# A change to a kernel

A Trainium2 kernel in Tile. Each change is traced through the code before it is run; then its result is given, and at the end why.

## The inputs

From the reference program:

~~~python
D_MODEL = 1024
BATCH = 1
SEQ = 512
DEPTH = 2
CTX_LEN = 256
GRID_W = 64
N_MOD = 6
RMS_EPS = 1e-6
NEG_INF = -1e30
D_POOL = D_MODEL // 2
POOL_WINDOWS = (2, 4, 8, 16)
D_POOL_GROUP = D_POOL // len(POOL_WINDOWS)
NA_HEAD_DIM = 64
D_NA = D_MODEL - D_POOL
NA_HEADS = D_NA // NA_HEAD_DIM
WIN_R = 8
WIN_C = 16
D_IN_EVEN = D_POOL + 3 * D_NA
RW_HEAD = 64
RW_HEADS = D_MODEL // RW_HEAD
DECAY_LORA = 64
AAA_LORA = 64
GATE_LORA = 128
GN_EPS = 64e-5
D_FF = 4 * D_MODEL
DEPTH_2 = 1
MLA_HEADS = 8
MLA_NOPE = 64
MLA_ROPE = 32
MLA_V = 64
MLA_Q_LORA = 512
MLA_KV_LORA = 256
DIL_HEADS = 8
DIL_HEAD_DIM = 64
DIL_PATTERNS = ((128, 1), (512, 4), (2048, 16))
DIL_WIDTH = DIL_HEADS * DIL_HEAD_DIM
MIX_WIDTH = MLA_HEADS * MLA_V + DIL_WIDTH
IN_COLS = MLA_Q_LORA + MLA_KV_LORA + MLA_ROPE + 3 * DIL_WIDTH
D_FF_2 = 2816
CONV_WIDTH = 3
ROPE_THETA = 10000.0
EPS = 1e-6
Q_BLOCK = 128
NEG_INF_2 = -1e30
_drawn_inputs = setup_inputs
def setup_inputs(seed=0):
    out = dict(first_inputs(seed))
    for name, value in second_inputs(seed + 1).items():
        if name != "x":
            out[name + "_2"] = value
    return out
def setup_inputs(seed=0):
    import zlib
    import numpy as np
    out = dict(_drawn_inputs(seed))
    spreads = {}
    factors = {'ev_rpb': 8.0,
     'rw_w1': 8.0,
     'rw_w2': 8.0,
     'rw_a0': 4.463,
     'rw_a1': 5.624,
     'rw_a2': 5.61,
     'rw_kk': 3.672,
     'rw_lnb': 8.0,
     'b_ada_2': 3.474,
     'g_mix_norm_2': 8.0,
     'g_q_lat_2': 8.0,
     'g_kv_lat_2': 8.0,
     'g_mla_q_nope_2': 8.0,
     'g_mla_q_pe_2': 8.0,
     'g_mla_k_nope_2': 8.0,
     'g_mla_k_pe_2': 8.0,
     'g_dil_q_2': 8.0,
     'g_dil_k_2': 8.0,
     'g_ffn_norm_2': 4.488,
     'b_conv_2': 8.0}
    for name, (base, spread) in spreads.items():
        noise = np.random.default_rng([zlib.crc32(name.encode()), seed]).standard_normal(out[name].shape)
        drawn = base * np.exp(spread * noise) if base else spread * noise
        out[name] = jnp.asarray(drawn.astype(out[name].dtype))
    for name, factor in factors.items():
        out[name] = (out[name] * factor).astype(out[name].dtype)
    return out
~~~

## The kernel

This version passes the check below. Parts that the changes do not touch are left out, as marked.

~~~python
import itertools
import math
from contextlib import ExitStack
import numpy as np
import concourse.bass as bass
import concourse.tile as tile
from concourse import mybir
F32 = mybir.dt.float32
F32R = mybir.dt.float32r
BF16 = mybir.dt.bfloat16
I32 = mybir.dt.int32
AF = mybir.ActivationFunctionType
ALU = mybir.AluOpType
AX = mybir.AxisListType
PSUM = bass.MemoryType.PSUM
DRAM = bass.MemoryType.DRAM
NX, NC_, D = 512, 256, 1024
NT = NX + NC_
NEG = -1e30
WSTART = (0, 8, 24, 32)
CH = 64
def _units(w, kb, cw):
    k, m = w.shape
    assert k == kb * 128 and m % cw == 0
    a = w.reshape(kb, 128, m // cw, cw).transpose(2, 1, 0, 3)
    return np.ascontiguousarray(a).reshape(m // cw, 128, kb * cw)
def _ada_units(w):
    a = w.reshape(2, 4, 128, 24, 256).transpose(3, 0, 2, 1, 4)
    return np.ascontiguousarray(a).reshape(24, 2, 128, 1024)
def _colv(v):
    return np.ascontiguousarray(np.asarray(v, np.float32).reshape(-1, 128).T)
COLS = {}
# ... lines 33 to 46 left out
NCOLS = _cols_layout()
CST = {}
def _consts():
# ... lines 50 to 67 left out
        tt = np.arange(64)
# ... lines 69 to 80 left out
    blk = np.concatenate([strict, incl], 1)
    parts["mscan"] = np.concatenate([blk, blk], 0)
    parts["mdiag"] = np.tile(strict[:32, :32], (4, 1))
# ... lines 84 to 110 left out
CST_ARR = _consts()
# ... lines 112 to 130 left out
    def put(name, arr):
        o, n = COLS[name]
        assert arr.shape == (128, n), (name, arr.shape)
        cols[:, o:o + n] = arr
# ... lines 135 to 209 left out
class Split:
    def __init__(self, pool, groups, tag="h", kb=8):
        self.t = {}
        for g, v, n, o in groups:
            self.t[g] = [pool.tile([128, kb, n], F32R, name=f"{tag}_{g}{p}", tag=f"{tag}_{g}{p}") for p in ("hi", "lo")]
    def tok(self, part, g):
        return self.t[g[0]][part][:, :, g[3] % NX:g[3] % NX + g[2]]
    def __call__(self, k, g):
        return [self.t[g[0]][p][:, k, g[3] % NX:g[3] % NX + g[2]] for p in (0, 1)]
class Prog:
    def __init__(self, tc, ins, out, dbg=None, stages=(0, 1, 2)):
        self.tc, self.nc, self.i, self.out, self.dbg = tc, tc.nc, ins, out, dbg
        self.stages = stages
        self.side = None
    def tap(self, name, ap):
        if self.dbg is not None and name in self.dbg:
            self.nc.sync.dma_start(self.dbg[name], ap)
    def col(self, name, j=0, n=1):
        o, k = COLS[name]
        return self.cols[:, o + j:o + j + n]
    def cst(self, name):
        o, n = CST[name]
        return self.cstt[:, o:o + n]
    def pt(self, tag, shape=(128, 512)):
        return self.psp[tag].tile(list(shape), F32, name=tag, tag=tag)
    def wload(self, src, n, queue=None):
        raw = self.wrp.tile([128, 2048], F32, name="wr", tag="wr")
        (queue or self.nc.sync).dma_start(raw[:, :n], src)
        return raw
    def wsplit(self, src, n=2048, eng=None):
        nc = self.nc
        raw = self.wload(src, n)
        hi = self.wsp.tile([128, 2048], F32R, name="wh", tag="wh")
        lo = self.wsp.tile([128, 2048], F32R, name="wl", tag="wl")
        nc.scalar.copy(hi[:, :n], raw[:, :n])
        (eng or nc.vector).tensor_tensor(lo[:, :n], raw[:, :n], hi[:, :n], ALU.subtract)
        return hi, lo
    def mm3(self, out, lhs, rhs, first=True, last=True):
        mm = self.nc.tensor.matmul
        mm(out, lhs[0], rhs[0], start=first, stop=False)
        mm(out, lhs[0], rhs[1], start=False, stop=False)
        return mm(out, lhs[1], rhs[0], start=False, stop=last)
    def split_sb(self, hi, lo, src):
        self.nc.scalar.copy(hi, src)
        self.nc.vector.tensor_tensor(lo, src, hi, ALU.subtract)
    def rsqrt_small(self, v, n, g=""):
        nc = self.nc
        r = self.small.tile([128, n], F32, name="rs_r", tag=f"rs_r{g}")
        t = self.small.tile([128, n], F32, name="rs_t", tag=f"rs_t{g}")
        nc.scalar.activation(t, v, AF.Sqrt)
        nc.vector.reciprocal(r, t)
        nc.vector.tensor_tensor(t, r, r, ALU.mult)
        nc.vector.tensor_tensor(t, t, v, ALU.mult)
        nc.vector.tensor_scalar(t, t, -0.5, 1.5, ALU.mult, ALU.add)
        nc.vector.tensor_tensor(r, r, t, ALU.mult)
        return r
    def bcast(self, r, n, bc=None, ng=1, rb=None):
        nc = self.nc
        nt = n // 128
        rb = rb or self.tmp.tile([128, 4, 128], F32, name="rb", tag="t")
        nc.vector.tensor_copy(rb[:, :nt, :].rearrange("p t (g k) -> p t g k", g=ng),
                              r.rearrange("p (t g) -> p t g", g=ng).unsqueeze(3).to_broadcast([128, nt, ng, 128 // ng]))
        bc = self.pt("st") if bc is None else bc
        for tt in range(nt):
            nc.tensor.matmul(bc[:, tt * 128:(tt + 1) * 128], rb[:, tt, :], self.cst("ident"), start=True, stop=True)
        return bc
    def norms(self):
        self.bp = self.tc.alloc_tile_pool(name=self.uniq("bp"), bufs=3, side="right")
    def uniq(self, name):
        self.nuniq = getattr(self, "nuniq", 0) + 1
        return f"{name}{self.nuniq}"
    def gt(self, g, tag="t", bufs=None):
        return self.bp.tile([128, 256], F32, name=tag, tag=f"{tag}{g}", bufs=bufs)
    def rms_bc(self, blocks, g, eps=1e-6):
        nc = self.nc
        ps = self.pt(f"s{g}")
# ... lines 286 to 291 left out
        for tt in range(2):
            nc.tensor.transpose(ps[:, 256 + tt * 128:384 + tt * 128], acc[:, tt * 128:(tt + 1) * 128], self.cst("ident"))
        v = self.small.tile([128, 2], F32, name="rms_v", tag=f"rms_v{g}")
# ... lines 295 to 297 left out
        return self.bcast(r, 256, ps, rb=self.gt(g).rearrange("p (t k) -> p t k", t=2))
    def modulate(self, blocks, g, bc, acol, scol, hi, lo, f32=None):
        nc = self.nc
        for i, b in enumerate(blocks):
# ... lines 302 to 310 left out
            nc.vector.scalar_tensor_tensor(lo[:, i, :], t, scol(i), hi[:, i, :], ALU.add, ALU.subtract)
    def residual(self, xs, ys, g, bc, gcol):
        nc = self.nc
        for i, (x, y) in enumerate(zip(xs, ys)):
            t = self.gt(g)
            nc.vector.scalar_tensor_tensor(t, y, gcol(i), bc[:, :256], ALU.mult, ALU.mult)
            nc.vector.tensor_tensor(x, x, t, ALU.add)
    def ada_vec(self, wname, bname, vecs, cgs, mod):
# ... lines 319 to 321 left out
        for cg in cgs:
            acc = [self.adap.tile([128, 256], F32, name=f"acc{v}", tag=f"acc{v}", bufs=self.ada_bufs) for v in range(nv)]
            for kq in range(4):
                raw = self.adap.tile([128, 2, 256], F32, name="adaw", tag="adaw", bufs=2)
# ... lines 326 to 338 left out
    def ada_step(self, acc, w, s, first, dve):
# ... lines 340 to 347 left out
        else:
            t = self.adap.tile([128, 256], F32, name="adat", tag="adat", bufs=3)
            nc.scalar.activation(t, w, AF.Copy, scale=s)
            nc.gpsimd.tensor_tensor(acc, acc, t, ALU.add)
    def ada_pool(self, bufs):
        self.ada_bufs = bufs
        self.adap = self.tc.alloc_tile_pool(name=self.uniq("adap"), bufs=2, side="right")
    def ada_sum(self, cg, acc, bname, mod):
        nc = self.nc
        nv = len(acc)
        ps = self.pt(self.adatag)
        for v in range(nv):
            for m in range(2):
                nc.tensor.transpose(ps[:, (m * nv + v) * 128:(m * nv + v + 1) * 128], acc[v][:, m * 128:(m + 1) * 128], self.cst("ident"))
        t = self.small.tile([128, 4], F32, name="ada_t", tag="ada_t")
        nc.vector.tensor_reduce(t[:, :2 * nv], ps[:, :256 * nv].rearrange("p (a b) -> p a b", b=128), AX.X, ALU.add)
        self.ada_bias(t, cg, nv, bname, mod)
    def ada_bias(self, ps, cg, nv, bname, mod):
        self.nc.vector.tensor_tensor(
            mod[:, cg * 2:(cg + 1) * 2, :], ps[:, :2 * nv].rearrange("p (a b) -> p a b", b=nv),
            self.col(bname, cg * 2, 2).unsqueeze(2).to_broadcast([128, 2, nv]), ALU.add)
    def pump(self, bi):
        if self.side is not None:
            with self.tc.issue_after(bi.ins):
                if next(self.side, 0) == 0:
                    self.side = None
    def drain(self):
        if self.side is not None:
            for _ in self.side:
                pass
            self.side = None
    def ada_first(self, act, mod):
# ... lines 380 to 385 left out
        for cg in range(8):
            if cg == 3:
                self.load_x()
            raws.append(room[cg] if cg < 6 else self.wrp.tile([128, 2048], F32, name="wr", tag="wr"))
            nc.sync.dma_start(raws[-1].rearrange("p (h c) -> p h c", h=2), self.i["ada0"][cg].rearrange("h p c -> p h c"))
        nc.sync.dma_start(self.x, self.i["xT"])
        sums = {}
        for cg in range(8):
# ... lines 394 to 404 left out
            acc = [self.adap.tile([128, 256], F32, name="acc", tag=f"acc{cg}{v}", bufs=1) for v in range(2)]
# ... lines 406 to 410 left out
    def run(self):
        tc, nc = self.tc, self.nc
        with ExitStack() as ctx:
            E = ctx.enter_context
            self.const = E(tc.tile_pool(name="const", bufs=1))
            self.small = E(tc.tile_pool(name="small", bufs=3))
# ... lines 417 to 420 left out
            self.dram = E(tc.tile_pool(name="dram", bufs=1, space=DRAM))
            self.cols = c.tile([128, NCOLS], F32, name="cols")
            nc.sync.dma_start(self.cols, self.i["cols"])
            self.cstt = c.tile([128, 128 + 4 + 6 + 64], F32, name="cst")
            nc.gpsimd.dma_start(self.cstt, self.i["cst"][:, :202])
            self.silu = c.tile([128, 3, 8], F32, name="silu")
            nc.scalar.activation(self.silu, self.cols[:, 0:24].rearrange("p (v k) -> p v k", v=3), AF.Silu)
            self.mod = [c.tile([128, 48, 2], F32, name="mod0"), c.tile([128, 48, 2], F32, name="mod1"),
                        c.tile([128, 48, 1], F32, name="mod2")]
# ... lines 430 to 432 left out
    def load_x(self):
        self.xp = self.tc.alloc_tile_pool(name=self.uniq("xp"), bufs=1, side="right")
        self.x = self.xp.tile([128, 8, NX], F32, name="x")
        self.ctx = self.xp.tile([128, 8, NC_], F32, name="ctx")
        self.nc.sync.dma_start(self.ctx, self.i["cT"])
    def psum(self, **bufs):
        for p in reversed(list(self.psp.values())):
            p.release()
        self.psp = {t: self.tc.alloc_tile_pool(name="ps_" + t, bufs=b, space=PSUM) for t, b in bufs.items()}
    def wpools(self, ctx, nr=2, ns=2):
        self.wrp = ctx.enter_context(self.tc.tile_pool(name="wrp", bufs=nr))
        if ns:
            self.wsp = ctx.enter_context(self.tc.tile_pool(name="wsp", bufs=ns))
    def vecs01(self):
        return self.silu[:, 0:2, :].rearrange("p v k -> p k v")
    def groups(self):
        return (("c", 1, NC_, NX), ("x", 0, NX, 0))
    def halves(self, groups):
        return tuple((g, v, 256, o + h) for g, v, n, o in groups for h in range(0, n, 256))
    def stream(self, g):
        _, v, n, o = g
        return [self.ctx[:, i, :] if v else self.x[:, i, o:o + n] for i in range(8)]
    def pair_order(self, a, fine):
        first, rest = fine[0], fine[1:]
        if len(fine) == 2:
            return [(a, fine[0]), (a + 1, fine[0]), (a, fine[1]), (a + 1, fine[1])]
        return [(a, first), (a + 1, first)] + [(u, g) for u in (a, a + 1) for g in rest]
    def ngcol(self, layer, i):
        return lambda j: self.col("ng", (layer * 4 + i) * 8 + j)
    def make_cols(self, layer, gname, part, idx, add1):
        nc = self.nc
        mod = self.mod[layer]
        nv = mod.shape[2]
        t = self.const.tile([128, 8, nv], F32, name=f"mc{layer}_{part}_{idx}")
        g = gname.unsqueeze(2).to_broadcast([128, 8, nv])
        m = mod[:, part * 8:(part + 1) * 8, :]
        if add1:
            nc.vector.scalar_tensor_tensor(t, m, 1.0, g, ALU.add, ALU.mult)
        else:
            nc.vector.tensor_tensor(t, m, g, ALU.mult)
        return t
    def layer0(self):
        tc, nc = self.tc, self.nc
        with ExitStack() as ctx:
            E = ctx.enter_context
            self.wpools(ctx)
            act = E(tc.tile_pool(name="l0act", bufs=1))
            ap = tc.alloc_tile_pool(name="l0att", bufs=1)
            kv = tc.alloc_tile_pool(name="l0kv", bufs=1)
# ... lines 482 to 498 left out
            yp = tc.alloc_tile_pool(name="l0y", bufs=1, side="right")
            y = yp.tile([128, 8, NT], F32, name="y", tag="y")
# ... lines 501 to 521 left out
        def finish(g):
            gi, v = fine.index(g), g[1]
            if g[0] not in h:
                h[g[0]] = Split(act, [q for q in groups if q[0] == g[0]])
            hs = h[g[0]]
            self.modulate(self.stream(g), gi, bcs.pop(g), lambda i: A2[:, i, v:v + 1],
                          lambda i: self.mod[layer][:, 24 + i, v:v + 1], hs.tok(0, g), hs.tok(1, g))
# ... lines 529 to 548 left out
    def mlp(self, layer, h, y, groups):
# ... lines 550 to 555 left out
        with ExitStack() as ctx:
            hp = ctx.enter_context(tc.tile_pool(name="hid", bufs=3))
            tp = ctx.enter_context(tc.tile_pool(name="hidt", bufs=2))
            fine = self.halves(groups)
            for j in range(8):
                fs = [[hp.tile([128, 2, nt], F32R, name=f) for f in ("fh", "fl")] for u in range(2)]
                w = {}
                for u, g in self.pair_order(0, fine) if j == 0 else [(u, g) for u in range(2) for g in groups]:
# ... lines 564 to 566 left out
                    for m in range(2):
# ... lines 568 to 573 left out
                        r = tp.tile([128, 512], F32, name="relu")
# ... lines 575 to 606 left out
    def even_mixer(self, act, ap, kv, h):
        tc, nc = self.tc, self.nc
        vd = self.dram.tile([NX, 512], F32, name="v_rows")
        ahl = [ap.tile([128, 4, NT], F32R, name=n) for n in ("a_hi", "a_lo")]
        qP = kv.tile([128, 4, NT], F32, name="qP")
        kT = kv.tile([128, 4, NT], F32, name="kT")
        vctx = kv.tile([128, 2, 512], F32, name="vctx")
        groups = self.groups()
        def cols(ps, w, m, g):
            _, v, n, o = g
            for k in range(8):
                s = slice(k * 256 + m * 128, k * 256 + (m + 1) * 128)
                bi = self.mm3(ps[:, :n], (w[0][:, s], w[1][:, s]), h(k, g), k == 0, k == 7)
            return bi
# ... lines 621 to 634 left out
        with ExitStack() as ctx:
            E = ctx.enter_context
            p1 = E(tc.tile_pool(name="ev1", bufs=2))
            p2 = E(tc.tile_pool(name="ev2", bufs=2))
            pp = E(tc.tile_pool(name="ev", bufs=1))
            po = pp.tile([128, 4, NT], F32, name="po")
            poolw = pp.tile([128, 512], F32, name="poolw", bufs=1)
            nc.gpsimd.dma_start(poolw, self.i["poolw"])
            for u in (6, 7):
                w = self.wsplit(self.i["evin"][u])
                c0 = (u - 6) * 256
                for tt in range(6):
# ... lines 647 to 653 left out
                    if tt < 4:
                        vs = p1.tile([128, 256], F32, name="vs", tag="psum_w")
# ... lines 656 to 675 left out
            def pooling():
                for u in (0, 1):
                    w = self.wsplit(self.i["evin"][u])
                    for m in range(2):
                        pss = [self.pt("mm") for g in groups]
                        for k in range(8):
                            s = slice(k * 256 + m * 128, k * 256 + (m + 1) * 128)
                            for ps, g in zip(pss, groups):
                                self.mm3(ps[:, :g[2]], (w[0][:, s], w[1][:, s]), h(k, g), k == 0, k == 7)
                            yield
                        for ps, g in zip(pss, groups):
                            self.pool_group(p1, u * 2 + m, ps, g[2], g[3], poolw, po)
# ... lines 688 to 702 left out
    def pool_group(self, p2, gi, ps, n, o, poolw, po):
        nc = self.nc
        W = n + 16
        up = p2.tile([128, NX + 16], F32, name="up", tag="up", bufs=1)
# ... lines 707 to 710 left out
        for i in range(gi + 1):
            nxt = p2.tile([128, NX + 16], F32, name="psum_w", tag="psum_w")
# ... lines 713 to 716 left out
        t = p2.tile([128, NX + 16], F32, name="pool_t", tag="psum_w")
# ... lines 718 to 722 left out
        ps = self.pt("st")
        nc.tensor.matmul(ps[:, :n], poolw[:, gi * 128:(gi + 1) * 128], t[:, :n], start=True, stop=True)
        nc.scalar.activation(po[:, gi, o:o + n], ps[:, :n], AF.Copy, scale=self.col("psc", gi))
    def attend(self, p2, qt, b, qP, kT, vd, vctx, chi, clo):
        nc = self.nc
        O = self.pt("st")
        if b is not None:
            ws = WSTART[b]
            vwin = p2.tile([128, 2, 512], F32, name="vwin", tag="vwin")
            for r in range(8):
                nc.sync.dma_start(vwin[(r % 4) * 32:(r % 4) * 32 + 32, r // 4, :], vd[r * 64 + ws:r * 64 + ws + 32, :])
        for hb in range(4):
            if b is not None:
                nab = p2.tile([128, 2, 256], F32, name="nab", tag="nab")
                nc.sync.dma_start(nab, self.i["nab"][b][:, hb * 512:(hb + 1) * 512].rearrange("p (h k) -> p h k", h=2))
            es = []
            for hh in range(2):
                r = slice(hh * 64, hh * 64 + 64)
                S = self.pt("a")
                e = p2.tile([128, 512], F32, name="e", tag="e", bufs=3)
                m = p2.tile([128, 4], F32, name="m", tag="m", bufs=4)
# ... lines 744 to 776 left out
    def pv(self, pool, out, es, vs):
# ... lines 778 to 780 left out
        for e in es:
# ... lines 782 to 784 left out
            pT = pool.tile([128, 512], F32, name="pT", tag="pT", bufs=3)
# ... lines 786 to 791 left out
    def layer1(self, bcs):
        tc, nc = self.tc, self.nc
        dt = lambda n, shape: self.dram.tile(shape, F32, name=n)
        self.b0, self.b1 = dt("b0", [16, 128, NT]), dt("b1", [16, 128, NT])
# ... lines 796 to 800 left out
        with ExitStack() as ctx:
            E = ctx.enter_context
            with ExitStack() as ctx2:
                self.wpools(ctx2)
                A1 = self.make_cols(1, self.col("ng", 32, 8), 1, 0, True)
                self.features(ctx2, A1, bcs)
                nc.sync.dma_start(xd, self.x)
                self.xp.release()
            self.psum(a=3, f=1, b0=1, b1=1, y=2)
            with ExitStack() as ctx2:
                self.scan(ctx2)
            self.psum(mm=4, s0=1, s1=1, s2=1, b=1)
            self.adatag = "b"
        self.xp = tc.alloc_tile_pool(name="xp", bufs=1)
        self.x = self.xp.tile([128, 8, NX], F32, name="x")
        nc.sync.dma_start(self.x, xd)
        gr = (("x", 0, NX, 0),)
        with ExitStack() as ctx:
            E = ctx.enter_context
            self.wpools(ctx)
            self.norms()
            act = E(tc.tile_pool(name="l1act", bufs=1))
            zp = E(tc.tile_pool(name="l1z", bufs=3))
            cat = Split(act, gr, "cat")
            y = act.tile([128, 8, NX], F32, name="y")
            for i in range(8):
                z = zp.tile([128, NX], F32, name="z")
# ... lines 828 to 836 left out
    def features(self, ctx, A1, bcs):
        tc, nc = self.tc, self.nc
        E = ctx.enter_context
        hp = E(tc.tile_pool(name="l1h", bufs=1))
        hx, hc = hp.tile([128, 8, NX + 2], F32, name="hx"), hp.tile([128, 8, NC_ + 2], F32, name="hc")
        xx, xc = hp.tile([128, 8, NX], F32, name="xx"), hp.tile([128, 8, NC_], F32, name="xc")
# ... lines 843 to 859 left out
        self.psum(mm=4, st=3, a=1)
        self.tmp = E(tc.tile_pool(name="tmp", bufs=3))
        hp = E(tc.tile_pool(name="l1m", bufs=1))
        p2 = E(tc.tile_pool(name="l1f", bufs=2))
        def mix(j, groups):
            hi = hp.tile([128, 8, NT], F32R, name="mixh", tag="mixh")
            lo = hp.tile([128, 8, NT], F32R, name="mixl", tag="mixl")
            for i in range(8):
                for g, v, n, o in groups:
                    h, d = (hc, xc) if g == "c" else (hx, xx)
                    t = self.tmp.tile([128, 512], F32, name="mix_t", tag="t")
                    nc.vector.scalar_tensor_tensor(t[:, :n], d[:, i, :], self.col("mu", j * 8 + i), h[:, i, 1:n + 1], ALU.mult, ALU.add)
                    self.split_sb(hi[:, i, o:o + n], lo[:, i, o:o + n], t[:, :n])
            return hi, lo
        both, xo = self.groups(), (("x", 0, NX, 0),)
        def lora(j, u, groups, evac):
            hi, lo = mix(j, groups)
            w = self.wsplit(self.i["lora1"][u], 1024)
            for g, v, n, o in groups:
                ps = self.pt("mm")
                for k in range(8):
                    s = slice(k * 128, (k + 1) * 128)
                    self.mm3(ps[:, :n], (w[0][:, s], w[1][:, s]), (hi[:, k, o:o + n], lo[:, k, o:o + n]), k == 0, k == 7)
                evac(g, n, ps)
        def evac_dir(dst, func):
            def f(g, n, ps):
                o = 0 if g == "c" else NC_
                nc.scalar.activation(dst[0:64, o:o + n], ps[0:64, :n], func)
                nc.scalar.activation(dst[64:128, o:o + n][:, ::-1], ps[64:128, :n], func)
            return f
        def split(t, n):
            hi, lo = (hp.tile([128, NT], F32R, name=k, tag=k) for k in ("lr_hi", "lr_lo"))
            self.split_sb(hi[:, :n], lo[:, :n], t[:, :n])
            return hi, lo
        def lora2(wname, t, bias, dst, sigmoid):
            hi, lo = split(t, NT)
            w = self.wsplit(self.i[wname])
            for h in range(16):
                s = slice(h * 128, (h + 1) * 128)
                u = p2.tile([128, NT], F32, name="lr_out", tag=("kblk", "kkblk", "rev")[h % 3])
# ... lines 900 to 906 left out
        hw = hp.tile([128, 2, 16], F32, name="hw")
        nc.vector.tensor_scalar(hw[:, 0, :], self.col("w0", 0, 16), 0.5, None, ALU.mult)
        nc.vector.tensor_scalar(hw[:, 1, :], self.col("a0", 0, 16), 0.5, None, ALU.mult)
        cmat = hp.tile([128, 128], F32, name="cmat")
        o, n = CST["cmat"]
        nc.gpsimd.dma_start(cmat, self.i["cst"][:, o:o + n])
        def hidden():
            return p2.tile([128, NT], F32, name="lr", tag="rev")
# ... lines 915 to 921 left out
        def evac_g(g, n, ps):
            nc.scalar.activation(t[:, :NX], ps, AF.Tanh, scale=0.5)
            nc.vector.tensor_scalar(t[:, :NX], t[:, :NX], 0.5, 0.5, ALU.mult, ALU.add)
# ... lines 925 to 927 left out
        for b in range(8):
# ... lines 929 to 931 left out
            u = p2.tile([128, NT], F32, name="g_out", tag=("kblk", "kkblk", "rev")[b % 3])
            nc.scalar.copy(u[:, :NX], ps)
            nc.sync.dma_start(self.gd[s, :], u[:, :NX])
        def rev(src, n, b, fwd, bwd):
            r = p2.tile([128, NT], F32, name="rev", tag="rev")
            if n == NT:
                nc.gpsimd.tensor_copy(r[:, 0:NC_][:, ::-1], src[:, 0:NC_])
                nc.gpsimd.tensor_copy(r[:, NC_:NT][:, ::-1], src[:, NC_:NT])
            else:
                nc.gpsimd.tensor_copy(r[:, 0:n][:, ::-1], src)
            nc.sync.dma_start(fwd[2 * b:2 * b + 2, 0:64, :], src)
            nc.sync.dma_start(bwd[2 * b:2 * b + 2, 64:128, :], r[:, :n])
# ... lines 944 to 956 left out
        def evac_k(b, pss):
            t = p2.tile([128, NT], F32, name="kblk", tag="kblk")
            kk = p2.tile([128, NT], F32, name="kkblk", tag="kkblk")
            kc = self.col("kk", b)
            ss = self.pt("st")
            for i, (ps, o, n) in enumerate(((pss[0], 0, NC_), (pss[1], NC_, NX))):
                nc.scalar.copy(t[:, o:o + n], ps[:, :n])
                sq = self.tmp.tile([128, 512], F32, name="sq", tag="t")
# ... lines 965 to 968 left out
            v = self.small.tile([128, 12], F32, name="kkv", tag="kkv")
# ... lines 970 to 977 left out
        def evac_v(b, pss):
            t = p2.tile([128, NT], F32, name="vblk", tag="kblk")
# ... lines 980 to 982 left out
            r = p2.tile([128, NT], F32, name="rev", tag="rev")
            nc.gpsimd.tensor_copy(r[:, 0:NC_][:, ::-1], t[:, 0:NC_])
            nc.gpsimd.tensor_copy(r[:, NC_:NT][:, ::-1], t[:, NC_:NT])
            for d, src in enumerate((t, r)):
                vt = p2.tile([128, 6, 128], F32, name="vtb", tag="kkblk")
# ... lines 988 to 994 left out
        def evac_r(b, pss):
            t = p2.tile([128, NT], F32, name="rblk", tag="kblk")
            nc.scalar.copy(t[:, :NX], pss[0])
            rev(t[:, :NX], NX, b, self.rd, self.rd)
        proj(0, "wr", xo, evac_r)
    def scan(self, ctx):
        tc, nc = self.tc, self.nc
        E = ctx.enter_context
        self.tmp = E(tc.tile_pool(name="tmp", bufs=3))
        cp = E(tc.tile_pool(name="sc_c", bufs=1))
        fp = E(tc.tile_pool(name="sc_f", bufs=1))
        f2 = E(tc.tile_pool(name="sc_f2", bufs=2))
        hp = E(tc.tile_pool(name="sc_h", bufs=4))
        sp = E(tc.tile_pool(name="sc_s", bufs=1))
        s2 = E(tc.tile_pool(name="sc_s2", bufs=2))
        zp = E(tc.tile_pool(name="sc_z", bufs=2))
        def const(name):
            o, n = CST[name]
            t = cp.tile([128, n], F32, name="c_" + name)
            nc.gpsimd.dma_start(t, self.i["cst"][:, o:o + n])
            return t
        mscan, mdiag = const("mscan"), const("mdiag")
        mreset = cp.tile([128, NT], BF16, name="mreset")
        nc.vector.memset(mreset, 1.0)
        nc.vector.memset(mreset[:, ::CH], 0.0)
        P = cp.tile([128, NT // CH, 1 + CH], F32, name="P")
        nc.vector.memset(P[:, :, 0:1], 1.0)
        T = cp.tile([128, 24, 64], F32, name="T")
        for q in (0, 2):
            nc.gpsimd.memset(T[q * 32:q * 32 + 32, :, 32:64], 0.0)
        al = cp.tile([128, 2, 16], F32, name="al")
        be = cp.tile([128, 2, 16], F32, name="be")
        ka = self.col("ka", 0, 16)
        for slot in range(2):
            rb, rk_ = (slice(0, 64), slice(64, 128)) if slot == 0 else (slice(64, 128), slice(0, 64))
            nc.vector.memset(al[rb, slot, :], -0.5)
            nc.vector.memset(be[rb, slot, :], -0.5)
            nc.vector.tensor_scalar(al[rk_, slot, :], ka[rk_], 0.5, None, ALU.mult)
            nc.vector.tensor_scalar(be[rk_, slot, :], ka[rk_], -0.5, 1.0, ALU.mult, ALU.add)
        for blk in range(8):
            self.scan_block(blk, mscan, mreset, mdiag, P, T, al, be, fp, f2, hp, sp, s2, zp)
    def scan_block(self, blk, mscan, mreset, mdiag, P, T, al, be, fp, f2, hp, sp, s2, zp):
        nc = self.nc
        C0 = math.exp(-0.5)
        NP = NT // CH
        ident = self.cst("ident")
        rows = slice(blk * 128, (blk + 1) * 128)
        cb = f"b{blk % 2}"
        Ld = sp.tile([128, 32, 64], F32, name="Ld", tag="Ld", bufs=2)
        nc.gpsimd.memset(Ld[:, 24:, :], 0.0)
        vb = f2.tile([128, NX], F32, name="vb", tag="vb", bufs=3)
        nc.sync.dma_start(vb, self.vd[rows, :])
        rk = f2.tile([128, 2, 64], F32, name="rk", tag="rk")
        nc.gpsimd.tensor_copy(rk, self.col("rk", blk * 2, 2).unsqueeze(2).to_broadcast([128, 2, 64]))
        dr = (slice(0, 64), slice(64, 128))
        PC = s2.tile([128, 2, NP], F32, name="PC", tag="PC", bufs=3)
        heads = []
        for hd in range(2):
            h = blk * 2 + hd
            def load(name, n, src):
                t = fp.tile([128, n], F32, name=name, tag=name)
                nc.sync.dma_start(t, src[h])
                return t
            base0, base1, rd = load("base0", NT, self.b0), load("base1", NT, self.b1), load("rdup", NX, self.rd)
            s, ta = load("sg", NT, self.sd), load("ta", NT, self.td)
            cs = fp.tile([128, NT], F32, name="cs", tag="cs")
# ... lines 1061 to 1065 left out
            f0 = fp.tile([128, NT], F32, name="f0", tag="sg")
# ... lines 1067 to 1071 left out
            for g in range(3):
                t = fp.tile([128, 4, 2, CH], F32, name="bk", tag="bk", bufs=6)
# ... lines 1074 to 1078 left out
            for g in range(3):
                G = hp.tile([128, 7 if g else 4, 4, CH], F32, name="G", tag=f"G{g > 0}", bufs=12 if g else 5)
                gs = slice(g * 256, (g + 1) * 256)
                for d, kk in enumerate((base0, base1)):
                    nc.vector.tensor_tensor(G[dr[d], d], v3(kk[dr[d], gs]), P[dr[d], g * 4:(g + 1) * 4, :CH], ALU.mult)
                if g:
                    nc.vector.tensor_tensor(G[:, 6], v3(rd[:, (g - 1) * 256:g * 256]), P[:, g * 4:(g + 1) * 4, 1:], ALU.mult)
                Gs.append(G)
            pr = fp.tile([128, NX], F32, name="prod", tag="cs")
            nc.vector.tensor_tensor(pr[0:64, :], rd[0:64, :], ta[0:64, NC_:], ALU.mult)
            nc.vector.tensor_tensor(pr[64:128, :][:, ::-1], rd[64:128, :], f0[64:128, NC_:], ALU.mult)
            bon = self.pt("f")
            vr = slice(hd * 64, hd * 64 + 64)
            nc.tensor.matmul(bon[vr, :], rk[:, hd, :], pr, start=True, stop=True)
            nc.vector.tensor_tensor(vb[vr, :], vb[vr, :], bon[vr, :], ALU.mult)
            heads.append((Gs, bk))
        def products(g, hd):
            Gs, bk = heads[hd]
            p0, na, G = g * 4, 2 if g else 1, Gs[g]
            pss = [self.pt("a").rearrange("p (c a t) -> p c a t", c=4, a=2) for d in range(2)]
# ... lines 1099 to 1112 left out
            nc.gpsimd.tensor_tensor(bg, bg, PC[:, hd, p0:p0 + 4].unsqueeze(2).to_broadcast([128, 4, 128]), ALU.mult)
        def turn(g, hd):
            Gs, bk = heads[hd]
            pt = self.pt("a")
            for c in range(4):
                nc.tensor.transpose(pt[:, c * 128:(c + 1) * 128], bk[g][:, c].rearrange("p a t -> p (a t)"), ident)
            nc.scalar.copy(Gs[g][:, 2:4].rearrange("p d c k -> p c d k"), pt.rearrange("p (c d k) -> p c d k", c=4, d=2))
# ... lines 1120 to 1125 left out
        M = sp.tile([128, 32, 32], F32, name="M")
        tmp = sp.tile([128, 32 * 32], F32, name="Mt", tag="Mt")
# ... lines 1128 to 1136 left out
        Tt = Ld[:, :, :32]
        Dd = sp.tile([128, 32, 32], F32, name="Dd", tag="Mt")
        nc.vector.transpose(Tt.rearrange("p u t -> p t u"), M)
        nc.vector.transpose(Dd.rearrange("p u s -> p s u"), M.rearrange("p t s -> p s t"))
        for q in range(4):
            r = slice(q * 32, q * 32 + 32)
            c0 = (q % 2) * 32
            nc.scalar.copy(T[r, :, c0:c0 + 32], Dd[r, :24, :])
        for hd in range(2):
            fps = self.pt(cb)
            for p in range(NP):
                for d in range(2):
                    a, b = d * 64, d * 64 + 32
                    nc.tensor.matmul(fps[b:b + 32, p * 32:(p + 1) * 32], Ld[a:a + 32, hd * NP + p, 32:64], Dd[a:a + 32, hd * NP + p, :],
                                     start=True, stop=True)
            Fs = M.rearrange("p a b -> p (a b)")[:, hd * NP * 32:(hd + 1) * NP * 32]
            for d in range(2):
                b = d * 64 + 32
                nc.scalar.copy(Fs[b:b + 32, :], fps[b:b + 32, :NP * 32])
            tps = self.pt(cb)
            for p in range(NP):
                for d in range(2):
                    a, b = d * 64, d * 64 + 32
                    nc.tensor.matmul(tps[b:b + 32, p * 32:(p + 1) * 32], Tt[b:b + 32, hd * NP + p, :], Fs[b:b + 32, p * 32:(p + 1) * 32],
                                     start=True, stop=True)
            for d in range(2):
                b = d * 64 + 32
                nc.scalar.copy(T[b:b + 32, hd * NP:(hd + 1) * NP, 0:32], tps[b:b + 32, :NP * 32].rearrange("p (c k) -> p c k", k=32))
        def fold(g):
            n = 2 if g else 1
            for hd in range(2):
                G = heads[hd][0][g]
                pp = self.pt(cb).rearrange("p (c a k) -> p c a k", c=4, a=2)
                for c in range(4):
                    for d in range(2):
                        nc.tensor.matmul(pp[dr[d], c, :n, :], T[dr[d], hd * NP + g * 4 + c, :],
                                         G[dr[d], 2 + d:6 + d:2, c, :] if g else G[dr[d], 2 + d, c, :].unsqueeze(1), start=True, stop=True)
                for d in range(2):
                    o = G[dr[d], 2 + d:6 + d:2] if g else G[dr[d], 2 + d].unsqueeze(1)
                    nc.scalar.copy(o.rearrange("p a c k -> p c a k"), pp[dr[d], :, :n, :])
        Y = (self.pt("y"), self.pt("y"))
        ZU = [None] * (NP + 1)
        def new_zu(p):
            t = zp.tile([128, 2, 2, 2, 64], F32, name="ZU", tag=f"ZU{blk % 2}")
            if p < NP:
                for d in range(2):
                    r = slice(64, 128) if d == 0 else slice(0, 64)
                    src = self.vt[d, p * CH:(p + 1) * CH, rows]
                    nc.sync.dma_start(t[r, d].rearrange("p z h k -> p z (h k)"), src.unsqueeze(1).to_broadcast([64, 2, 128]))
            return t
# ... lines 1187 to 1189 left out
        fold(0)
        for p in range(NP):
            if p + 1 < NP:
                ZU[p + 1] = new_zu(p + 1)
            zu, g, c = ZU[p], p // 4, p % 4
            ps = self.pt(cb)
            h3 = lambda o: ps[:, o:o + 128].rearrange("p (h k) -> p h k", h=2)
            x3, z3 = h3(0), h3(128)
            for hd in range(2):
                for d in range(2):
                    nc.tensor.matmul(x3[dr[d], hd, :], heads[hd][0][g][:, d, c, :], zu[:, d, 0, hd, :], start=True, stop=True)
            nc.scalar.copy(zu[dr[0], 0, 1], x3[dr[0]])
            nc.vector.tensor_copy(zu[dr[1], 1, 1], x3[dr[1]])
            if p + 1 < NP:
                zd = s2.tile([128, 2, 64], F32, name="zdec", tag=f"zdec{blk % 2}", bufs=1)
                for d in range(2):
                    nc.gpsimd.tensor_tensor(zd[dr[d]], zu[dr[d], d, 0], PC[dr[d], :, p].unsqueeze(2).to_broadcast([64, 2, 64]), ALU.mult)
            if p + 1 < NP:
                for hd in range(2):
                    for d in range(2):
                        nc.tensor.matmul(z3[dr[d], hd, :], heads[hd][0][g][:, 2 + d, c, :], zu[:, d, 1, hd, :], start=True, stop=True)
                for d in range(2):
                    nc.vector.tensor_tensor(ZU[p + 1][dr[d], d, 0], zd[dr[d]], z3[dr[d]], ALU.add)
            if p >= 4:
                yc = slice((p - 4) * 64, (p - 3) * 64)
                for hd in range(2):
                    for d in range(2):
                        nc.tensor.matmul(Y[d][dr[hd], yc], zu[dr[d], d, 0, hd, :], heads[hd][0][g][dr[d], 6, c, :], start=True, stop=False)
                for d in range(2):
                    for hd in range(2):
                        nc.tensor.matmul(Y[d][dr[hd], yc], zu[:, d, 1, hd, :], heads[hd][0][g][:, 4 + d, c, :], start=False, stop=True)
            if p in (1, 5):
                fold(g + 1)
        y = self.tmp.tile([128, NX], F32, name="ysb", tag="t")
        nc.scalar.copy(y, Y[0])
        nc.vector.tensor_tensor(y, y, Y[1][:, ::-1], ALU.add)
        if blk == 0:
            self.tap("ysum0", y)
        sq = self.tmp.tile([128, 512], F32, name="sq", tag="t")
        nc.scalar.activation(sq, y, AF.Square)
        ss = self.pt(cb)
        for tt in range(4):
            nc.tensor.matmul(ss[:, tt * 2:tt * 2 + 2], sq[:, tt * 128:(tt + 1) * 128], self.cst("sel64"), start=True, stop=True)
        v = self.small.tile([128, 8], F32, name="gnv", tag="gnv")
        nc.vector.tensor_scalar(v, ss[:, :8], 64e-5, None, ALU.add)
        r = self.rsqrt_small(v, 8)
        bc = self.bcast(r, NX, self.pt(cb), ng=2)
        nc.vector.scalar_tensor_tensor(y, y, self.col("lng", blk), bc, ALU.mult, ALU.mult)
        nc.vector.scalar_tensor_tensor(y, y, self.col("lnb", blk), vb, ALU.add, ALU.add)
        g = f2.tile([128, NX], F32, name="g", tag="g", bufs=1)
        nc.sync.dma_start(g, self.gd[rows, :])
        nc.vector.tensor_tensor(y, y, g, ALU.mult)
        nc.sync.dma_start(self.zd[rows, :], y)
    def dense(self, ps, n, w, stride, off, act, o=0):
        hi, lo = act
        k1 = hi.shape[1]
        for k in range(k1):
            s = slice(k * stride + off, k * stride + off + 128)
            self.mm3(ps[:, :n], (w[0][:, s], w[1][:, s]), (hi[:, k, o:o + n], lo[:, k, o:o + n]), k == 0, k == k1 - 1)
    def rope_tables(self, p, t2, which):
        nc = self.nc
        ang = t2.tile([128, NX], F32, name="ang", tag="ang")
        k = t2.tile([128, NX], F32, name="angk", tag="angk")
# ... lines 1253 to 1264 left out
        sin = p.tile([128, NX], F32, name="sin" + which)
        cos = p.tile([128, NX], F32, name="cos" + which)
# ... lines 1267 to 1273 left out
    def head_norm(self, t2, ps, sel, gcol, dst, rows=slice(0, 128)):
        nc = self.nc
        t = t2.tile([128, NX], F32, name="hn_t", tag="hn_t")
        nc.scalar.copy(t, ps)
        sq = self.tmp.tile([128, 512], F32, name="sq", tag="t")
        nc.scalar.activation(sq, ps, AF.Square)
        ss = self.pt("st")
        for tt in range(4):
            nc.tensor.matmul(ss[:, tt * 2:tt * 2 + 2], sq[:, tt * 128:(tt + 1) * 128], sel, start=True, stop=True)
        v = self.small.tile([128, 8], F32, name="hnv", tag="gnv")
        nc.vector.tensor_scalar(v, ss[:, :8], 1e-6, None, ALU.add)
        bc = self.bcast(self.rsqrt_small(v, 8), NX, ng=2)
        nc.vector.scalar_tensor_tensor(dst[rows], t[rows], gcol[rows], bc[rows], ALU.mult, ALU.mult)
    def rope(self, t2, q, rot, cos, sin, dst, rows=slice(0, 128)):
        nc = self.nc
        ps = self.pt("a")
        nc.tensor.matmul(ps, rot, q, start=True, stop=True)
        t = t2.tile([128, NX], F32, name="rope_t", tag="hn_t")
        nc.vector.tensor_tensor(t[rows], ps[rows], sin[rows], ALU.mult)
        nc.vector.tensor_tensor(q[rows], q[rows], cos[rows], ALU.mult)
        nc.vector.tensor_tensor(dst[rows], q[rows], t[rows], ALU.add)
    def stage2(self, bcs):
# ... lines 1296 to 1298 left out
        with ExitStack() as ctx:
            E = ctx.enter_context
            p = E(tc.tile_pool(name="s2a", bufs=1))
            QD, KD = p.tile([128, 4, NX], F32, name="QD"), p.tile([128, 4, NX], F32, name="KD")
            vdt = p.tile([128, 4, 512], F32, name="vdt")
            ctx1 = ctx.enter_context(ExitStack())
            p1 = ctx1.enter_context(tc.tile_pool(name="s2a1", bufs=1))
            qlh, qll = p1.tile([128, 4, NX], F32R, name="qlh"), p1.tile([128, 4, NX], F32R, name="qll")
            kvh, kvl = p1.tile([128, 2, NX], F32R, name="kvh"), p1.tile([128, 2, NX], F32R, name="kvl")
            kpe = p1.tile([128, NX], F32, name="kpe")
            self.ropec = {}
            for n in ("rotd", "rotm", "invfd", "invfm", "sgnd", "sgnm"):
                o, k = CST[n]
                t = p1.tile([128, k], F32, name="c_" + n)
                nc.gpsimd.dma_start(t, self.i["cst"][:, o:o + k])
                self.ropec[n] = t
            sc = p1.tile([128, 2], F32, name="scg")
            nc.vector.tensor_scalar(sc[:, 0:1], self.col("gq"), 96.0 ** -0.5, None, ALU.mult)
            nc.vector.tensor_scalar(sc[:, 1:2], self.col("gdq"), 0.125, None, ALU.mult)
            with ExitStack() as ctx2:
                E2 = ctx2.enter_context
                self.wpools(ctx2)
                self.tmp = E2(tc.tile_pool(name="tmp", bufs=3))
                t2 = E2(tc.tile_pool(name="s2t", bufs=2))
                h1 = E2(tc.tile_pool(name="s2h", bufs=1))
                A1 = self.make_cols(2, self.col("gmix", 0, 8), 1, 0, True)
                pi = t2.tile([128, NX], I32, name="posi", tag="hn_t")
                nc.gpsimd.dma_start(pi, self.i["pos"].to_broadcast([128, NX]))
                self.posf = h1.tile([128, NX], F32, name="posf")
# ... lines 1328 to 1330 left out
                hi = h1.tile([128, 8, NX], F32R, name="h_hi")
                lo = h1.tile([128, 8, NX], F32R, name="h_lo")
# ... lines 1333 to 1338 left out
                lat = h1.tile([128, 6, NX], F32, name="lat")
# ... lines 1340 to 1344 left out
                for u in range(9):
# ... lines 1346 to 1354 left out
                    for m in range(2):
# ... lines 1356 to 1360 left out
                        else:
                            isq = b < 10
                            qn = t2.tile([128, NX], F32, name="qn", tag="qn")
# ... lines 1364 to 1373 left out
            pb = E(tc.tile_pool(name="s2b", bufs=1, side="right"))
            Q, K = pb.tile([128, 8, NX], F32, name="Q"), pb.tile([128, 8, NX], F32, name="K")
            vm = pb.tile([128, 4, 512], F32, name="vm")
            with ExitStack() as ctx2:
                E2 = ctx2.enter_context
                self.wpools(ctx2)
                self.tmp = E2(tc.tile_pool(name="tmp", bufs=3))
                t2 = E2(tc.tile_pool(name="s2t", bufs=2))
# ... lines 1382 to 1394 left out
                for u in range(2):
                    w = self.wsplit(self.i["wqb"][u])
                    for m in range(4):
                        ps = self.pt("mm")
                        self.dense(ps, NX, w, 512, m * 128, (qlh, qll))
                        qn = t2.tile([128, NX], F32, name="qn", tag="qn")
# ... lines 1401 to 1403 left out
            with ExitStack() as ctx2:
                E2 = ctx2.enter_context
                act = E2(tc.tile_pool(name="s2act", bufs=1))
                chi, clo = act.tile([128, 8, NX], F32R, name="c_hi"), act.tile([128, 8, NX], F32R, name="c_lo")
                with ExitStack() as ctx3:
                    t2 = ctx3.enter_context(tc.tile_pool(name="s2at", bufs=2))
                    t1 = ctx3.enter_context(tc.tile_pool(name="s2am", bufs=1))
                    self.psum(mm=2, st=2, a=2, b=2)
                    masks = []
                    for n in ("mcaus", "mdil"):
                        o, k = CST[n]
                        t = t1.tile([128, k], F32, name="c_" + n)
# ... lines 1416 to 1430 left out
        self.psum(mm=6, s0=1, s1=1)
        with ExitStack() as ctx:
            E = ctx.enter_context
            self.wpools(ctx)
            self.norms()
            p = E(tc.tile_pool(name="s2f", bufs=1))
            A2 = self.make_cols(2, self.col("gffn", 0, 8), 4, 1, True)
            hi, lo = p.tile([128, 8, NX], F32R, name="h_hi"), p.tile([128, 8, NX], F32R, name="h_lo")
            y = p.tile([128, 8, NX], F32, name="y")
# ... lines 1440 to 1444 left out
            hp = E(tc.tile_pool(name="s2hid", bufs=14))
            t2 = E(tc.tile_pool(name="s2ft", bufs=2))
            for half in range(2):
                hid = []
                for m in range(half * 11, half * 11 + 11):
                    w = self.wsplit(self.i["wup"][m])
                    uv = []
                    for gv in range(2):
# ... lines 1453 to 1455 left out
                        t = t2.tile([128, NX], F32, name="conv", tag=f"conv{gv}")
# ... lines 1457 to 1463 left out
                    fh, fl = hp.tile([128, NX], F32R, name="fh"), hp.tile([128, NX], F32R, name="fl")
# ... lines 1465 to 1478 left out
    def cst_selm(self, p):
        o, n = CST["selm"]
        self.selm = p.tile([128, n], F32, name="c_selm")
        self.nc.gpsimd.dma_start(self.selm, self.i["cst"][:, o:o + n])
        return self.selm
    def causal(self, t2, i, kind, mask, Q, K, vm, QD, KD, vdt, chi, clo):
# ... lines 1485 to 1487 left out
        O = self.pt("st")
        v = vm if kind == 0 else vdt
        for hb in range(4):
            es = []
            for h in (hb * 2, hb * 2 + 1):
                S = self.pt("a")
# ... lines 1494 to 1498 left out
                s = t2.tile([128, 512], F32, name="s", tag="s", bufs=3)
                m = t2.tile([128, 4], F32, name="m", tag="m", bufs=4)
# ... lines 1501 to 1509 left out
_OUT = ((8, 128, NX), "float32")
def kernel(**inputs):
    import concourse.bacc as bacc
    from concourse.bass_utils import run_bass_kernel_spmd
    arrays = prep(inputs)
    nc = bacc.Bacc("TRN2", target_bir_lowering=False, num_devices=1)
    ins = {k: nc.dram_tensor(f"in_{k}_dram", v.shape, mybir.dt.from_np(v.dtype), kind="ExternalInput").ap() for k, v in arrays.items()}
    out = nc.dram_tensor("out_0_dram", _OUT[0], F32, kind="ExternalOutput").ap()
    with tile.TileContext(nc, schedule_with_timeline_sim=True) as tc:
        Prog(tc, ins, out).run()
    r = run_bass_kernel_spmd(nc, [{f"in_{k}_dram": v for k, v in arrays.items()}], core_ids=[0])
    y = r.results[0]["out_0_dram"].reshape(D, NX)
    return np.ascontiguousarray(y.T).reshape(1, NX, D)
~~~

## The check

Each version is built for the chip and then run in the instruction-level simulator with its race detector on. The run must end, and the outputs must be finite and agree with the reference within bounds. A version can fail by a data race, a semaphore race, a deadlock, NaN or inf, wrong values, a read of memory that it has not written, or a refusal by the build. The simulator fills memory that was never written with NaN and refuses most reads of bytes that still belong to an earlier tile. Tile gives a tile its slot at its first write; tiles of one tag take their slots in the order in which the code first writes them, while other ready work may be reordered; a deadlock over slots is found when the kernel is built.

## Change 1, to the kernel above

~~~diff
--- before.py
+++ after.py
@@ -1143,21 +1143,21 @@
             c0 = (q % 2) * 32
             nc.scalar.copy(T[r, :, c0:c0 + 32], Dd[r, :24, :])
         for hd in range(2):
-            fps = self.pt(cb)
+            fps = self.pt("f")
             for p in range(NP):
                 for d in range(2):
                     a, b = d * 64, d * 64 + 32
                     nc.tensor.matmul(fps[b:b + 32, p * 32:(p + 1) * 32], Ld[a:a + 32, hd * NP + p, 32:64], Dd[a:a + 32, hd * NP + p, :],
                                      start=True, stop=True)
-            Fs = M.rearrange("p a b -> p (a b)")[:, hd * NP * 32:(hd + 1) * NP * 32]
+            Fs = Ld[:, hd * NP:(hd + 1) * NP, 32:64]
             for d in range(2):
                 b = d * 64 + 32
-                nc.scalar.copy(Fs[b:b + 32, :], fps[b:b + 32, :NP * 32])
-            tps = self.pt(cb)
+                nc.scalar.copy(Fs[b:b + 32], fps[b:b + 32, :NP * 32].rearrange("p (c k) -> p c k", k=32))
+            tps = self.pt("f")
             for p in range(NP):
                 for d in range(2):
                     a, b = d * 64, d * 64 + 32
-                    nc.tensor.matmul(tps[b:b + 32, p * 32:(p + 1) * 32], Tt[b:b + 32, hd * NP + p, :], Fs[b:b + 32, p * 32:(p + 1) * 32],
+                    nc.tensor.matmul(tps[b:b + 32, p * 32:(p + 1) * 32], Tt[b:b + 32, hd * NP + p, :], Fs[b:b + 32, p, :],
                                      start=True, stop=True)
             for d in range(2):
                 b = d * 64 + 32
@@ -1166,7 +1166,7 @@
             n = 2 if g else 1
             for hd in range(2):
                 G = heads[hd][0][g]
-                pp = self.pt(cb).rearrange("p (c a k) -> p c a k", c=4, a=2)
+                pp = self.pt("f").rearrange("p (c a k) -> p c a k", c=4, a=2)
                 for c in range(4):
                     for d in range(2):
                         nc.tensor.matmul(pp[dr[d], c, :n, :], T[dr[d], hd * NP + g * 4 + c, :],
@@ -1174,7 +1174,7 @@
                 for d in range(2):
                     o = G[dr[d], 2 + d:6 + d:2] if g else G[dr[d], 2 + d].unsqueeze(1)
                     nc.scalar.copy(o.rearrange("p a c k -> p c a k"), pp[dr[d], :, :n, :])
-        Y = (self.pt("y"), self.pt("y"))
+        Y = self.pt("y")
         ZU = [None] * (NP + 1)
         def new_zu(p):
             t = zp.tile([128, 2, 2, 2, 64], F32, name="ZU", tag=f"ZU{blk % 2}")
@@ -1187,7 +1187,8 @@
         ZU[0] = new_zu(0)
         for d in range(2):
             nc.gpsimd.memset(ZU[0][d * 64:d * 64 + 64, d, 0], 0.0)
-        fold(0)
+        for g in range(3):
+            fold(g)
         for p in range(NP):
             if p + 1 < NP:
                 ZU[p + 1] = new_zu(p + 1)
@@ -1211,29 +1212,26 @@
                 for d in range(2):
                     nc.vector.tensor_tensor(ZU[p + 1][dr[d], d, 0], zd[dr[d]], z3[dr[d]], ALU.add)
             if p >= 4:
-                yc = slice((p - 4) * 64, (p - 3) * 64)
+                yc = slice((p - 4) * 64, (p - 3) * 64), slice((11 - p) * 64, (12 - p) * 64)
+                tk = slice(None), slice(None, None, -1)
                 for hd in range(2):
                     for d in range(2):
-                        nc.tensor.matmul(Y[d][dr[hd], yc], zu[dr[d], d, 0, hd, :], heads[hd][0][g][dr[d], 6, c, :], start=True, stop=False)
+                        nc.tensor.matmul(Y[dr[hd], yc[d]], zu[dr[d], d, 0, hd, :], heads[hd][0][g][dr[d], 6, c, tk[d]], start=p == 4 and d == 0, stop=False)
                 for d in range(2):
                     for hd in range(2):
-                        nc.tensor.matmul(Y[d][dr[hd], yc], zu[:, d, 1, hd, :], heads[hd][0][g][:, 4 + d, c, :], start=False, stop=True)
-            if p in (1, 5):
-                fold(g + 1)
+                        nc.tensor.matmul(Y[dr[hd], yc[d]], zu[:, d, 1, hd, :], heads[hd][0][g][:, 4 + d, c, tk[d]], start=False, stop=p == NP - 1 and d == 1)
         y = self.tmp.tile([128, NX], F32, name="ysb", tag="t")
-        nc.scalar.copy(y, Y[0])
-        nc.vector.tensor_tensor(y, y, Y[1][:, ::-1], ALU.add)
+        nc.scalar.copy(y, Y)
         if blk == 0:
             self.tap("ysum0", y)
         sq = self.tmp.tile([128, 512], F32, name="sq", tag="t")
         nc.scalar.activation(sq, y, AF.Square)
-        ss = self.pt(cb)
         for tt in range(4):
-            nc.tensor.matmul(ss[:, tt * 2:tt * 2 + 2], sq[:, tt * 128:(tt + 1) * 128], self.cst("sel64"), start=True, stop=True)
+            nc.tensor.matmul(Y[:, tt * 2:tt * 2 + 2], sq[:, tt * 128:(tt + 1) * 128], self.cst("sel64"), start=True, stop=True)
         v = self.small.tile([128, 8], F32, name="gnv", tag="gnv")
-        nc.vector.tensor_scalar(v, ss[:, :8], 64e-5, None, ALU.add)
+        nc.vector.tensor_scalar(v, Y[:, :8], 64e-5, None, ALU.add)
         r = self.rsqrt_small(v, 8)
-        bc = self.bcast(r, NX, self.pt(cb), ng=2)
+        bc = self.bcast(r, NX, Y, ng=2)
         nc.vector.scalar_tensor_tensor(y, y, self.col("lng", blk), bc, ALU.mult, ALU.mult)
         nc.vector.scalar_tensor_tensor(y, y, self.col("lnb", blk), vb, ALU.add, ALU.add)
         g = f2.tile([128, NX], F32, name="g", tag="g", bufs=1)
~~~

### Trace

1. The hunks in order.
- `fps`, `tps`: PSUM tag `cb` (`b0`/`b1`) becomes `f`, pool `f=1`, shared with `bon`.
- `Fs`: moves from a view of `M` to `Ld[:, hd*12:(hd+1)*12, 32:64]`; the copy and the `tps` moving operand are re-indexed.
- `pp` in `fold`: tag `f`.
- `Y`: one PSUM tile [128,512] of tag `y` (`y=2`) instead of two.
- `fold(0..2)` all run before the `p` loop; the calls at p=1 and p=5 go.
- `Y` matmuls: both directions go into one bank, d=1 with mirrored columns and a reversed moving operand; `start` only at p=4, d=0; `stop` only at p=11, d=1.
- Evacuation: one copy, the reversed add is removed; `ss` and `bc` reuse `Y`.

2. Tag `f`, one slot. Write order per block: `bon`(hd0), `bon`(hd1), `fps`0, `tps`0, `fps`1, `tps`1, six `pp`. Does a reader of one tile depend on a later tile of the tag? `bon` is read by `tensor_tensor(vb[vr, :], vb[vr, :], bon[vr, :])`. `fps` is read by the copy into `Fs`, which needs only the `fps` matmuls. `tps` is read by the copy into `T`, `pp` by the copy into `G`. Each frees the slot without a later one.

3. Across blocks: `bon` of block k+1 must wait for the last `pp` of block k. `fold(2)` of block k needs `T` and `G` of block k only. `G` tags have `bufs=12 if g else 5`; a block takes 4 of `GTrue` and 2 of `GFalse`, all allocated in the head loop before any fold. `T` is rewritten by block k+1 after block k's folds read it, which now happens earlier. All edges point forward in program order, so no cycle forms. The lines of `products` and those between `turn` and `M` are partly left out; any use of `f` there is not seen.

4. Moving `fold(1)` and `fold(2)` forward. Inputs: `T[dr[d], hd*NP + g*4 + c, :]`, indices 0..23, written in the `hd` loop above, the `q` loop and, for the zero blocks, the memset in `scan`; `G[dr[d], 2+d:6+d:2]`, written before `M`, not in the `p` loop. Fold rewrites slots 2+d and 4+d on rows `dr[d]`. The `p` loop only reads `G` and first reads group g at p=4g, after the old fold too. Values are the same.

5. `Fs` inside `Ld`. `fps` reads `Ld[a:a + 32, hd * NP + p, 32:64]` with a=0, 64: partitions 0-31 and 64-95. The copy writes `Fs[b:b + 32]` with b=32, 96: partitions 32-63 and 96-127, columns 32:64. The two sets are disjoint. `Tt = Ld[:, :, :32]` occupies columns 0:32, untouched. Were partitions 32-63, columns 32:64 still needed? Any earlier readers would stand in left-out lines, which precede the transpose `nc.vector.transpose(Tt..., M)`; Tile orders write after read on `Ld`. Shapes: `Fs[b:b+32]` is [32,12,32], and `fps[b:b+32, :384]` rearranged with k=32 is [32,12,32]. `Fs[b:b + 32, p, :]` is [32,32], starting at partition b like `Tt[b:b+32, ...]`. hd=1, p=11 gives unit 23 of 32. Every byte read there was written by the copy.

6. Row tiles in `fps`/`tps`: d=0 writes quadrant 1, d=1 quadrant 3. Different quadrants, no shared bank × quadrant. `pp`: d=0 rows 0-63 write partitions 0-63, d=1 rows 64-127 write 64-127. Also apart.

7. Written-bits of `Y`. The Trainium skill, "PSUM — Partial Sum Buffer", states that a starting matmul clears the bits over the whole bank on the quadrants it writes, and that later ones add where set and overwrite where clear.
- p=4: hd0 d0 starts, clears quadrants 0-1, writes columns 0:64. hd0 d1 overwrites 448:512 (11-4=7). hd1 d0 starts on quadrants 2-3, leaving 0-1 alone. hd1 d1 overwrites 448:512. The second group adds onto set bits.
- p=5: d0 64:128, d1 384:448, both clear, overwrite then add.
- p=7: d0 192:256, d1 256:320. All columns now set.
- p=8: d0 256:320 adds onto d1's p=7 result; d1 192:256 adds onto d0's p=7 result.
- p=11: d0 448:512, d1 0:64, both add.
Each column gets one contribution from each direction.

8. Mirroring. The old sum was `y[j] = Y0[j] + Y1[511-j]`, with `Y1[(p-4)*64 + t]` landing at 511-(p-4)*64-t = (11-p)*64 + (63-t). The new matmul writes column (11-p)*64+u from moving column 63-u. They agree. Whether a moving operand may step -1 the Trainium skill does not say; this stays an open build risk.

9. Row tiles into `Y`. The first group is `matmul(Y[dr[hd], yc[d]], zu[dr[d], d, 0, hd, :], heads[hd][0][g][dr[d], 6, c, tk[d]])`. The operands start at partition 0 for d=0 and 64 for d=1, with 64 rows each. The Trainium skill, "TensorE: Matmul & The Clock Gate", ties the row tile to the operands' start partition and says matmuls in different row groups run concurrently. The loop is `for hd: for d:`, so at p=4 hd0 d0 (rows 0-63) is directly followed by hd0 d1 (rows 64-127). Both write partitions 0-63 of the one bank of `Y`, columns 0:64 and 448:512. Before, `Y[0]` and `Y[1]` were two live tiles in two banks, which kept the row tiles apart; hd0 d1 and hd1 d0 also differed in quadrant. Does anything order the pair now? They name disjoint columns, so no data dependency joins them. Tile gives two TensorE instructions queue order only, which does not suffice across row tiles. The Trainium skill, "PSUM — Partial Sum Buffer", says two TensorE writes from different row tiles of one tiling mode into one bank × quadrant collide, and that software must synchronise them. No wait stands between the two lines. The conflict exists at blk 0, p=4, hd0, and repeats for hd1 and every p up to 11.

10. Reuse of `Y` at the end. `nc.scalar.copy(y, Y)` reads all 512 columns, all written. The `sel64` matmuls need `sq`, which needs `y`, so they follow the copy; they use `start=True` and overwrite columns 0:8. `v` reads those; `bcast` matmuls need `rb` from `r` from `v`, and overwrite with `start=True`. `y` then reads `bc`. One `y` slot per block out of two leaves no shortage. The removed add carried only a dependency on `Y[1]`, which the copy now covers.

11. Weighing. Slots, `Fs`, folds, bits and mirroring all close. The reversed moving operand could be refused at build, which would come first but is only possible. The row-tile pair of step 9 is present in every block on every schedule, with nothing but queue order between its writes. The forecast is a PSUM bank conflict reported as a data race at the first `Y` matmuls of block 0, p=4.

Verdict before the run: it fails with a data race (chance of passing: 22 in 100).

### Result

The version failed with a data race.

~~~text
PsumBankConflict: PSUM bank conflict (core 0): PE WRITE(y_14069) and the earlier PE WRITE(y_14069) both use PSUM bank 6, partitions 0-31, and nothing orders them: the earlier instruction is PE instruction #7161 and engine PE is only synchronized with PE instructions through #7160. PSUM collision: two Tensor Engine matmuls from different row tiles (stationary operands at SBUF partitions 0 and 64, tiling mode 64x64) write the same PSUM bank quadrant (partitions 0-63 and 0-63) without ordering. The PE array runs different row tiles of one tiling mode concurrently; on trn2 this is NRT error 1004 (PSUM_COLLISION) at 4 or more fp32 columns per matmul and silently wrong sums at 1-2 columns.
Prior Instruction I-14236 :  PE Matmult wait:S[DVE_49]>=1548 out=[dt.float32@y_14069_set:[[512, 64], [1, 64]]] in=[dt.float32@G_13683_set+1536:[[1792, 64], [1, 64]], dt.float32@ZU_14198_set:[[512, 64], [1, 64]]] start_tensor_calc=True stop_tensor_calc=False tile_size=(64, 64) tile_position=(0, 0) 
Current Instruction I-14237 :  PE Matmult out=[dt.float32@y_14069_set+448:[[512, 64], [1, 64]]] in=[dt.float32@G_13683_set+116287:[[1792, 64], [-1, 64]], dt.float32@ZU_14198_set+33024:[[512, 64], [1, 64]]] start_tensor_calc=False stop_tensor_calc=False tile_size=(64, 64) tile_position=(64, 0) 
~~~

## Trying a fix

Step 9 found it: PE #7161 (I-14236, tile_position (0, 0)) and I-14237 (position (64, 0)) are hd 0, d 0 and 1 at p 4, both in bank 6, partitions 0-63. The repair must separate the row tiles; each direction's 128-row matmul, already in the code, can stand between.

~~~diff
--- before.py
+++ after.py
@@ -1218,6 +1218,4 @@
                     for d in range(2):
                         nc.tensor.matmul(Y[dr[hd], yc[d]], zu[dr[d], d, 0, hd, :], heads[hd][0][g][dr[d], 6, c, tk[d]], start=p == 4 and d == 0, stop=False)
-                for d in range(2):
-                    for hd in range(2):
                         nc.tensor.matmul(Y[dr[hd], yc[d]], zu[:, d, 1, hd, :], heads[hd][0][g][:, 4 + d, c, tk[d]], start=False, stop=p == NP - 1 and d == 1)
         y = self.tmp.tile([128, NX], F32, name="ysb", tag="t")
~~~

Each quadrant pair now sees row tile 0, all 128 rows, row tile 64, all 128 rows. The full-row matmul shares row groups with both neighbours and changes the tiling mode. Starts, bits, columns and slot counts stay the same, and queue order in the bank keeps the sequence. The risk is that the check wants a semaphore wait and does not count a mode change as ordering; the words "of one tiling mode" speak against that. Chance of passing: 71 in 100.

The patched version failed with a data race.

~~~text
PsumBankConflict: PSUM bank conflict (core 0): PE WRITE(y_14069) and the earlier PE WRITE(y_14069) both use PSUM bank 6, partitions 64-95, and nothing orders them: the earlier instruction is PE instruction #7174 and engine PE is only synchronized with PE instructions through #7165. PSUM collision: two Tensor Engine matmuls from different row tiles (stationary operands at SBUF partitions 0 and 64, tiling mode 64x64) write the same PSUM bank quadrant (partitions 64-127 and 64-127) without ordering. The PE array runs different row tiles of one tiling mode concurrently; on trn2 this is NRT error 1004 (PSUM_COLLISION) at 4 or more fp32 columns per matmul and silently wrong sums at 1-2 columns. Order the two with a semaphore wait, or put them on different banks. (neuron-cc's scheduler fences such pairs, in a pass concourse does not run; Tile serializes the accesses to each PSUM bank.)
[cut]
~~~

### A second try, on top of the first

The first cause stands, but its patch fell short. The conflict is still two 64x64 row tiles in bank 6, now partitions 64-127, which are hd 1. #7174 is its d 0 write, and the current instruction, whose lines are cut, is its d 1 write. PE was synchronized only through #7165, so the 128-row matmul between the two did not count as ordering. That hd 0 was not reported likely rests on waits that happened to cover it. The message asks for a semaphore wait or different banks. No printed dependency puts a wait between the two, so the fault is the line `Y = self.pt("y")`. Each direction again gets its own tile of tag y, which has two slots, with its own start. The mirrored columns, the early folds, tag f and the reuse at the end stay.

~~~diff
--- before.py
+++ after.py
@@ -1175,5 +1175,5 @@
                     o = G[dr[d], 2 + d:6 + d:2] if g else G[dr[d], 2 + d].unsqueeze(1)
                     nc.scalar.copy(o.rearrange("p a c k -> p c a k"), pp[dr[d], :, :n, :])
-        Y = self.pt("y")
+        Y = (self.pt("y"), self.pt("y"))
         ZU = [None] * (NP + 1)
         def new_zu(p):
@@ -1217,8 +1217,11 @@
                 for hd in range(2):
                     for d in range(2):
-                        nc.tensor.matmul(Y[dr[hd], yc[d]], zu[dr[d], d, 0, hd, :], heads[hd][0][g][dr[d], 6, c, tk[d]], start=p == 4 and d == 0, stop=False)
-                        nc.tensor.matmul(Y[dr[hd], yc[d]], zu[:, d, 1, hd, :], heads[hd][0][g][:, 4 + d, c, tk[d]], start=False, stop=p == NP - 1 and d == 1)
+                        nc.tensor.matmul(Y[d][dr[hd], yc[d]], zu[dr[d], d, 0, hd, :], heads[hd][0][g][dr[d], 6, c, tk[d]], start=True, stop=False)
+                for d in range(2):
+                    for hd in range(2):
+                        nc.tensor.matmul(Y[d][dr[hd], yc[d]], zu[:, d, 1, hd, :], heads[hd][0][g][:, 4 + d, c, tk[d]], start=False, stop=True)
         y = self.tmp.tile([128, NX], F32, name="ysb", tag="t")
-        nc.scalar.copy(y, Y)
+        nc.scalar.copy(y, Y[0])
+        nc.vector.tensor_tensor(y, y, Y[1], ALU.add)
         if blk == 0:
             self.tap("ysum0", y)
@@ -1226,9 +1229,9 @@
         nc.scalar.activation(sq, y, AF.Square)
         for tt in range(4):
-            nc.tensor.matmul(Y[:, tt * 2:tt * 2 + 2], sq[:, tt * 128:(tt + 1) * 128], self.cst("sel64"), start=True, stop=True)
+            nc.tensor.matmul(Y[0][:, tt * 2:tt * 2 + 2], sq[:, tt * 128:(tt + 1) * 128], self.cst("sel64"), start=True, stop=True)
         v = self.small.tile([128, 8], F32, name="gnv", tag="gnv")
-        nc.vector.tensor_scalar(v, Y[:, :8], 64e-5, None, ALU.add)
+        nc.vector.tensor_scalar(v, Y[0][:, :8], 64e-5, None, ALU.add)
         r = self.rsqrt_small(v, 8)
-        bc = self.bcast(r, NX, Y, ng=2)
+        bc = self.bcast(r, NX, Y[0], ng=2)
         nc.vector.scalar_tensor_tensor(y, y, self.col("lng", blk), bc, ALU.mult, ALU.mult)
         nc.vector.scalar_tensor_tensor(y, y, self.col("lnb", blk), vb, ALU.add, ALU.add)
~~~

Of the 64-row matmuls, row tile 0 now writes only Y[0] and row tile 64 only Y[1], two live tiles in two banks, as in the passing version. Each column is opened once and closed once, and the mirrored columns make the plain add correct. Both y slots are held per block, but every release lies ahead of the next block's writes. What remains is a fault in later code, such as values from Fs in Ld or a slot order on tag f. Chance of passing: 90 in 100.

The patched version passed the check.

The run confirms that one bank per direction removes the conflict, and that the early folds, `Fs` in `Ld`, tag `f`, the mirrored columns and the reuse of `Y[0]` pass together; none was tested alone, and the patched version was not run on a chip. The patch cures the fault. It gives up the single bank and the single evacuation, since the add of `Y[1]` returns. That waits covered hd 0 in the first try was a guess. That #7174 is the d 0 write and the current instruction the d 1 write was inferred from the partitions, since the instruction lines are cut; in either order a 128-row matmul stands between them in the code.

## Why change 1 failed

The rule that decides is given by the message and by the skill pages cited in step 9: different row tiles of one tiling mode run concurrently, and two of them writing one bank and quadrant collide unless software orders them; disjoint columns do not help. Before the change, `Y = (self.pt("y"), self.pt("y"))` protected these lines. A chip would be harmed (not run): at 64 fp32 columns per matmul, message and skill page both give error 1004.

The trace in hindsight. The forecast was right, and step 9 decided it. The doubt of step 8 about a moving operand with step -1 is settled for the build and the simulator: the patched version keeps it and passes with the right values; its behaviour on a chip is not run. The one-bank written-bit count of step 7 was never reached by a finished run, since the patched version starts each direction in its own bank. Steps 3, 4 and 5 rested partly on left-out lines; the patched version keeps tag `f`, the early folds and `Fs` in `Ld`, and its pass bears them out.

To carry over. When a change merges two PSUM tiles into one, list the matmuls that now share the bank and compare their operands' start partitions and output quadrants. Matmuls from different row tiles of one tiling mode into one bank and quadrant, with nothing to order them, can collide even on disjoint columns, and a full-row matmul placed between them did not count as ordering in the check; use different banks or a semaphore wait.
